# A change to a kernel

A Trainium2 kernel in Tile for eight cores. Each change is traced through the code before it is run; then its result is given, and at the end why.

## The inputs

From the reference program:

~~~python
D_MODEL = 1024
BATCH = 1
SEQ = 1024
DEPTH = 1
CHUNK = 64
N_META = 16
ATTN_HEADS = 8
ATTN_HEAD_DIM = 64
ATTN_WIDTH = ATTN_HEADS * ATTN_HEAD_DIM
Q_BLOCK = 128
SSM_WIDTH = 512
SSM_GROUP = 16
SSM_GROUPS = SSM_WIDTH // SSM_GROUP
SSM_STATE = 64
D_FF = 2816
CONV_WIDTH = 3
RMS_EPS = 1e-6
SPLITS = (ATTN_WIDTH, 2 * ATTN_WIDTH, 3 * ATTN_WIDTH, 3 * ATTN_WIDTH + ATTN_HEADS,
          3 * ATTN_WIDTH + ATTN_HEADS + SSM_WIDTH)
IN_WIDTH = 3 * ATTN_WIDTH + ATTN_HEADS + SSM_WIDTH + 2 * D_MODEL
kernel_name = "hybrid_fox_s5_convffn_meta"
_drawn_inputs = setup_float32
def setup_float32(seed: int = 0) -> dict:
    key = jax.random.key(0)
    ks = jax.random.split(key, 24)
    f32 = jnp.float32
    n = lambda k, shape, s: jax.random.normal(k, shape, f32) * s
    L = DEPTH
    log_dt = jax.random.uniform(ks[13], (L, SSM_GROUPS), f32, math.log(1e-3), math.log(1e-1))
    lam_im = jnp.broadcast_to(math.pi * jnp.arange(SSM_STATE, dtype=f32), (L, SSM_GROUPS, SSM_STATE))
    return {
        "x": jax.random.normal(ks[0], (BATCH, SEQ, D_MODEL), f32),
        "meta_tokens": n(ks[1], (N_META, D_MODEL), 1.0),
        "norm_mix_g": 1.0 + n(ks[2], (L, D_MODEL), 0.02),
        "w_in": n(ks[3], (L, D_MODEL, IN_WIDTH), D_MODEL ** -0.5),
        "b_forget": 2.0 + n(ks[4], (L, ATTN_HEADS), 0.5),
        "w_attn_out": n(ks[5], (L, ATTN_WIDTH, D_MODEL), ATTN_WIDTH ** -0.5),
        "ssm_lambda_re": -0.5 + n(ks[6], (L, SSM_GROUPS, SSM_STATE), 0.01),
        "ssm_lambda_im": lam_im + n(ks[7], (L, SSM_GROUPS, SSM_STATE), 0.01),
        "ssm_b_re": n(ks[8], (L, SSM_GROUPS, SSM_STATE, SSM_GROUP), (2 * SSM_GROUP) ** -0.5),
        "ssm_b_im": n(ks[9], (L, SSM_GROUPS, SSM_STATE, SSM_GROUP), (2 * SSM_GROUP) ** -0.5),
        "ssm_c_re": n(ks[10], (L, SSM_GROUPS, SSM_GROUP, SSM_STATE), SSM_STATE ** -0.5),
        "ssm_c_im": n(ks[11], (L, SSM_GROUPS, SSM_GROUP, SSM_STATE), SSM_STATE ** -0.5),
        "ssm_d": n(ks[12], (L, SSM_WIDTH), 1.0),
        "ssm_log_dt": log_dt,
        "w_glu": n(ks[14], (L, SSM_WIDTH, 2 * D_MODEL), SSM_WIDTH ** -0.5),
        "w_o": n(ks[15], (L, D_MODEL, D_MODEL), D_MODEL ** -0.5),
        "norm_ffn_g": 1.0 + n(ks[16], (L, D_MODEL), 0.02),
        "w_ffn_up": n(ks[17], (L, D_MODEL, 2 * D_FF), D_MODEL ** -0.5),
        "ffn_conv_w": n(ks[18], (L, CONV_WIDTH, 2 * D_FF), CONV_WIDTH ** -0.5),
        "ffn_conv_b": n(ks[19], (L, 2 * D_FF), 0.01),
        "w_ffn_down": n(ks[20], (L, D_FF, D_MODEL), D_FF ** -0.5),
        "norm_final_g": 1.0 + n(ks[21], (D_MODEL,), 0.02),
    }
def setup_float32(seed=0):
    import zlib
    import numpy as np
    out = dict(_drawn_inputs(seed))
    spreads = {}
    factors = {'norm_mix_g': 6.29,
     'ssm_lambda_re': 8.0,
     'ssm_lambda_im': 2.953,
     'ssm_b_re': 4.144,
     'ssm_b_im': 4.179,
     'ssm_c_re': 4.199,
     'ssm_c_im': 4.172,
     'ssm_log_dt': 3.037,
     'norm_ffn_g': 4.012,
     'ffn_conv_b': 8.0,
     'norm_final_g': 2.747}
    for name, (base, spread) in spreads.items():
        noise = np.random.default_rng([zlib.crc32(name.encode()), seed]).standard_normal(out[name].shape)
        drawn = base * np.exp(spread * noise) if base else spread * noise
        out[name] = __import__('jax').numpy.asarray(drawn.astype(out[name].dtype))
    for name, factor in factors.items():
        out[name] = (out[name] * factor).astype(out[name].dtype)
    return out
def setup_inputs():
    return {k: jnp.asarray(v).astype(jnp.bfloat16) for k, v in setup_float32(0).items()}
~~~

## The kernel

This version passes the check below.

~~~python
import math
from concourse import bass, mybir
from concourse.libnrt import PhysicalAddress, get_dma_mask_from_physical, logical_to_physical_core_id
from concourse.masks import make_identity
BF = mybir.dt.bfloat16
F32 = mybir.dt.float32
ACT = mybir.ActivationFunctionType
ALU = mybir.AluOpType
AX = mybir.AxisListType
D = 1024
L = 1040
NM = 16
KT = 8
CH4 = [(0, 272), (272, 256), (528, 256), (784, 256)]
NF = 22
NRING = 11
NRING2 = 11
EPS = 1e-6
MAGIC = 12582912.0
NEG = -1e30
TILES = [(128 * i, min(128, L - 128 * i)) for i in range(9)]
CH = [(0, 512), (512, 512), (1024, 16)]
R3 = [(0, 3), (3, 3), (6, 2)]
DEP = mybir.DependencyInfo(mybir.DependencyClass.Sync, mybir.DependencyReason.DATA)
def _ins(i):
    return getattr(i, 'ins', i)
def input_shard_spec():
    return {}
def kernel(tc, ins, outs):
    nc = tc.nc
    V, S, G, T, SY = nc.vector, nc.scalar, nc.gpsimd, nc.tensor, nc.sync
    pid = nc.partition_id()
    out = outs[0]
    from contextlib import ExitStack
    es = ExitStack()
    with es:
        sb = es.enter_context(tc.tile_pool(name="sb", bufs=1))
        cur = [sb]
        def tl(shape, dt, name, pool=None, **kw):
            return (pool or cur[0]).tile(shape, dt, name=name, **kw)
        kw = dict(allow_slow_non_contiguous=True)
        gx = tl([128, 2, 8, 130], BF, "gx")
        az = tl([128, 8, 130], BF, "az")
        xnT = tl([128, KT, L], BF, "xnT")
        def ovl(ap2, lo, n):
            a = ap2[:, lo : lo + n]
            return bass.AP(a.tensor, a.offset, [list(a.ap[0]), [128, 8], [1, n]])
        def a2a(dst, src, sem, acq):
            inc = cc.remote_dma_broadcast_einops(dst, src, remote_sem=sem, rearrange="R p S f -> S p R f")
            cc.wait_inc(sem, inc, acquire=[acq])
        ms = tc.manual_schedule()
        ms.__enter__()
        ident = tl([128, 128], BF, "ident")
        make_identity(nc, ident[:])
        ones_f = tl([128, 128], F32, "ones_f")
        V.memset(ones_f[:], 1.0)
        ones_b = tl([128, 128], BF, "ones_b")
        V.memset(ones_b[:], 1.0)
        tri = tl([128, 128], F32, "tri")
        G.affine_select(out=tri[:], in_=ones_f[:], pattern=[[1, 128]], compare_op=ALU.is_ge, fill=0.0, base=0, channel_multiplier=-1)
        zer = tl([128, 128], BF, "zer")
        V.memset(zer[:], 0.0)
        msk = tl([128, 128], BF, "msk")
        G.affine_select(out=msk[:], in_=zer[:], pattern=[[-1, 128]], compare_op=ALU.is_ge, fill=NEG, base=0, channel_multiplier=1)
        epsb = tl([128, 1], F32, "epsb")
        V.memset(epsb[:], EPS)
        idx = tl([128, 147], F32, "idx")
        G.iota(idx[:, 0:9], [[1, 9]], base=0, channel_multiplier=0, allow_small_or_imprecise_dtypes=True)
        G.iota(idx[:, 9:139], [[8, 130]], base=0, channel_multiplier=0, allow_small_or_imprecise_dtypes=True)
        G.iota(idx[:, 139:147], [[-1, 8]], base=7, channel_multiplier=0, allow_small_or_imprecise_dtypes=True)
        x = ins["x"][0]
        meta = ins["meta_tokens"]
        gmr = tl([8, 2, 128], BF, "gmr")
        S.dma_start(out=gmr[:, 0], in_=ins["norm_mix_g"].rearrange("o (k p) -> (o k) p", p=128))
        w_in = ins["w_in"][0].rearrange("(k p) n -> p k n", p=128)
        wall = tl([128, KT, 514], BF, "wall")
        V.memset(wall[:, :, 193:194], 0.0)
        SY.dma_start_transpose(out=xnT[:, :, 16:144], in_=x[0:128, :])
        SY.dma_start_transpose(out=xnT[:, :, 0:16], in_=meta[:, :])
        SY.dma_start_transpose(out=xnT[:, :, 144:272], in_=x[128:256, :])
        for lo, hi in ((256, 512), (512, 768), (768, 1024)):
            SY.dma_start_transpose(out=xnT[:, :, 16 + lo : 16 + hi], in_=x[lo:hi, :])
        for dst, base in ((0, 0), (64, 512), (128, 1024), (194, 1544)):
            S.dma_start(out=wall[:, :, dst : dst + 64], in_=w_in[:, :, bass.ds(pid * 64 + base, 64)])
        S.dma_start(out=wall[:, :, 192:193], in_=w_in[:, :, bass.ds(pid + 1536, 1)], **kw)
        lre = tl([128, 2], BF, "lre")
        lim = tl([128, 2], BF, "lim")
        ldt = tl([128, 2], BF, "ldt")
        bre = tl([128, 2, 16], BF, "bre")
        bim = tl([128, 2, 16], BF, "bim")
        cre = tl([32, 2, 64], BF, "cre")
        cim = tl([32, 2, 64], BF, "cim")
        g4 = bass.ds(pid * 4, 4)
        for h in range(2):
            src = ins["ssm_log_dt"][:, g4].rearrange("o (p g) -> o g p", g=2)[:, h, :]
            G.dma_start(out=ldt[64 * h : 64 * h + 64, :], in_=src.to_broadcast([64, 2]), **kw)
        G.dma_start(out=lre[:], in_=ins["ssm_lambda_re"][0, g4, :].rearrange("(p g) n -> (g n) p", g=2), **kw)
        G.dma_start(out=lim[:], in_=ins["ssm_lambda_im"][0, g4, :].rearrange("(p g) n -> (g n) p", g=2), **kw)
        G.dma_start(out=bre[:], in_=ins["ssm_b_re"][0, g4].rearrange("(p g) n c -> (g n) p c", g=2), **kw)
        G.dma_start(out=bim[:], in_=ins["ssm_b_im"][0, g4].rearrange("(p g) n c -> (g n) p c", g=2), **kw)
        for t, nm in ((cre, "ssm_c_re"), (cim, "ssm_c_im")):
            for p in range(2):
                src = ins[nm][0, bass.ds(pid * 4 + 2 * p, 2)].rearrange("g c n -> c g n")
                SY.dma_start(out=t[16 * p : 16 * p + 16], in_=src, **kw)
        bfg = tl([128, 1], BF, "bfg")
        SY.dma_start(out=bfg[:], in_=ins["b_forget"][:, bass.ds(pid, 1)].to_broadcast([128, 1]), **kw)
        dc1 = tl([32, 2], BF, "dc1")
        SY.dma_start(out=dc1[:], in_=ins["ssm_d"][0, bass.ds(pid * 64, 64)].rearrange("(p h) -> h p", p=2), **kw)
        for j in range(2):
            SY.dma_start(
                out=wall[:, :, 258 + 128 * j : 386 + 128 * j],
                in_=w_in[:, :, bass.ds(pid * 128 + 2056 + 1024 * j, 128)],
            )
        ms.__exit__(None, None, None)
        wat = tl([128, 4, D], BF, "wat")
        wgl = tl([128, 4, 2 * D], BF, "wgl")
        wo = tl([128, 8, D], BF, "wo")
        for h in range(2):
            SY.dma_start(out=wgl[:, 2 * h : 2 * h + 2], in_=ins["w_glu"][0, 256 * h : 256 * h + 256].rearrange("(k p) n -> p k n", p=128))
        SY.dma_start(out=wat[:], in_=ins["w_attn_out"][0].rearrange("(k p) n -> p k n", p=128))
        cvr = tl([44, 4, 128], BF, "cvr")
        SY.dma_start(out=cvr[:, 0:3], in_=ins["ffn_conv_w"][0].rearrange("j (f p) -> f j p", p=128))
        SY.dma_start(out=cvr[:, 3], in_=ins["ffn_conv_b"][0].rearrange("(f p) -> f p", p=128))
        SY.dma_start(out=gmr[:, 1], in_=ins["norm_ffn_g"].rearrange("o (k p) -> (o k) p", p=128))
        gl = tl([128, D], BF, "gl")
        SY.dma_start(out=gl[:], in_=ins["norm_final_g"].rearrange("(o d) -> o d", o=1).to_broadcast([128, D]), **kw)
        for h in range(2):
            SY.dma_start(out=wo[:, 4 * h : 4 * h + 4], in_=ins["w_o"][0, 512 * h : 512 * h + 512].rearrange("(k p) n -> p k n", p=128))
        rg = es.enter_context(tc.tile_pool(name="rg", bufs=NRING))
        w_up = ins["w_ffn_up"][0].rearrange("(k p) n -> p k n", p=128)
        sent = []
        def fetch(o, i):
            d = SY.dma_start(out=o, in_=i)
            if len(sent) >= 2:
                tc.add_manual_dep(_ins(d), _ins(sent[-2]).name, DEP)
            sent.append(d)
        order = []
        for g in range(NF // 2):
            order += [("u", g, 0), ("u", g, 1)] + ([("d", g - 1, 0)] if g else [])
        order.append(("d", NF // 2 - 1, 0))
        wt = {}
        def load(key, pool, name):
            kind, g, h = key
            w = wt[key] = pool.tile([128, 2048], BF, name=name)
            if kind == "u":
                fetch(w[:].rearrange("p (k n) -> p k n", k=KT), w_up[:, :, 2816 * h + 256 * g : 2816 * h + 256 * g + 256])
            else:
                fetch(w[:].rearrange("p (t n) -> p t n", t=2), ins["w_ffn_down"][0, 256 * g : 256 * g + 256, :].rearrange("(t p) n -> p t n", p=128))
        for key in order[0:NRING]:
            load(key, rg, "rg")
        psA = tc.tile_pool(name="psA", bufs=2, space=bass.MemoryType.PSUM)
        ps = psA.__enter__()
        def two():
            return ps.tile([128, 2, 512], F32, name="two")
        turn = [0]
        def one(dt=F32, w=512):
            turn[0] ^= 1
            return ps.tile([128, w], dt, name="pa" if turn[0] else "pb", bufs=1)
        def other(dt=F32, w=512):
            return ps.tile([128, w], dt, name="other")
        tm_cm = tc.tile_pool(name="tm", bufs=1)
        tm = tm_cm.__enter__()
        cur[0] = tm
        ms = tc.manual_schedule()
        ms.__enter__()
        def flat(t):
            return t[:].rearrange("a b c -> a (b c)")
        def bc(col, n):
            return col.unsqueeze(2).to_broadcast([col.shape[0], 2, n])
        NI = 147
        f2 = [128, 2]
        gmf = tl([128, KT, 2], BF, "gmf")
        lr, li, dt, aa, th, thn, u1, qa, qb, den, qre, qim = (
            tl(f2, F32, n) for n in "lr li dt aa th thn u1 qa qb den qre qim".split()
        )
        mag = tl([128, 2, NI], F32, "mag")
        ang = tl([128, 2, 2, NI], F32, "ang")
        angn = tl([128, 2, 2, NI], F32, "angn")
        sn = tl([128, 2, 2, NI], F32, "sn")
        sink = sn[:, 0, :, 9:139]
        cosk = sn[:, 1, :, 9:139]
        pw = tl([128, 2, 2, 17], F32, "pw")
        npw = tl([128, 2, 2, 17], F32, "npw")
        v1 = pw[:, 0, :, 1]
        bm = tl([128, 2, 2, 2, 16], F32, "bm")
        bmb = tl([128, 2, 2, 32], BF, "bmb")
        cm = tl([128, 2, 2, 2, 16], F32, "cm")
        tb = tl([128, 2, 2, 16], F32, "tb")
        cl = tl([128, 2, 2, 12, 32], BF, "cl")
        bv = tl([128, 2, 2, 8, 32], BF, "bv")
        tt1 = tl([128, 2, 9, 32], F32, "tt1")
        tt2 = tl([128, 2, 9, 32], F32, "tt2")
        q1 = tl([128, L], BF, "q1")
        k1 = tl([128, L], BF, "k1")
        q2 = tl([128, L], BF, "q2")
        k2 = tl([128, L], BF, "k2")
        rsB = tl([128, 1056], F32, "rsB")
        rsT = tl([32, 1056], F32, "rsT")
        rs = tl([128, 9], F32, "rs")
        va = tl([128, 9, 64], BF, "va")
        zf = tl([128, 9], F32, "zf")
        lf = tl([128, 9], F32, "lf")
        l1 = tl([128, 9], F32, "l1")
        bff = tl([128, 1], F32, "bff")
        rsU = tl([128, 260], F32, "rsU")
        ub = tl([128, 2, 260], BF, "ub")
        gt = tl([128, 2, L], BF, "gt")
        azs = tl([128, L], BF, "azs")
        w1 = tl([128, 2, 2, 2, 128], BF, "w1")
        w3 = tl([128, 2, 2, 128], BF, "w3")
        dcf = tl([128, 2], F32, "dcf")
        dgm = tl([128, 2, 128], BF, "dgm")
        st = tl([128, 2, 2, 131], BF, "st")
        xs = tl([128, 2, 260], F32, "xs")
        ya, yb, sa, sbt = (tl([128, 2, 130], F32, n) for n in "ya yb sa sbt".split())
        m1, m2, m3, m4 = ang[:, 0, :, 0:130], ang[:, 1, :, 0:130], angn[:, 0, :, 0:130], angn[:, 1, :, 0:130]
        inc_ = tl([128, 10], F32, "inc_")
        ncum = tl([128, 9], F32, "ncum")
        sp = tl([128, 9, 3], BF, "sp")
        nm = tl([128, 10], F32, "nm")
        dmy = tl([128, 1], F32, "dmy")
        dena = tl([128, 10], F32, "dena")
        xlT = sb.tile([128, 8, 130], BF, name="xlT")
        for t, v in ((rs, 1.0), (zf, 0.0), (bm, 0.0), (cm, 0.0)):
            V.memset(t[:], v)
        V.memset(cl[:, :, :, 0:3, :], 0.0)
        V.memset(rsB[0:32, L:1056], 1.0)
        V.memset(inc_[:, 0:1], 0.0)
        V.memset(st[:, :, :, 0:1], 0.0)
        V.memset(q1[64:67, :], 1.0)
        def gain(eng, lo, hi):
            eng.tensor_tensor(wall[:, :, lo:hi], wall[:, :, lo:hi], gmf[:, :, 1:2].to_broadcast([128, KT, hi - lo]), ALU.mult)
        sqs = {}
        def square(c, eng):
            c0, n = CH4[c]
            sqs[c] = tm.tile([128, KT, 272], BF, name="sq", bufs=2)
            a = xnT[:, :, c0 : c0 + n]
            if eng is S:
                S.activation(sqs[c][:, :, 0:n], a, ACT.Square)
            else:
                V.tensor_tensor(sqs[c][:, :, 0:n], a, a, ALU.mult)
        pqs = []
        def proj(c):
            c0, n = CH4[c]
            if c % 2 == 0:
                pqs.append(two())
            pq = pqs[-1][:, c % 2, 0:n]
            for k in range(KT):
                T.matmul(pq, lhsT=wall[:, k, 0:128], rhs=xnT[:, k, c0 : c0 + n], start=(k == 0), stop=(k == KT - 1))
        def ssq(c):
            c0, n = CH4[c]
            pn = (one, other)[c % 2]()
            for k in range(KT):
                T.matmul(pn[:, 0:n], lhsT=ones_b[:], rhs=sqs[c][:, k, 0:n], start=(k == 0), stop=(k == KT - 1))
            S.activation(rsB[:, c0 : c0 + n], pn[:, 0:n], ACT.Abs_reciprocal_sqrt, scale=1.0 / D, bias=epsb[:])
        def rcol(c):
            c0, n = CH4[c]
            a, e = (c0 + 31) // 32 * 32, (c0 + n + 31) // 32 * 32
            if c == 3:
                e = 1024
                V.transpose(rsT[:, 1024:1056], rsB[0:32, 1024:1056])
            V.transpose(rsT[:, a:e], rsB[0:32, a:e])
        qks = {}
        def qmul(c):
            c0, n = CH4[c]
            qks[c] = tm.tile([128, 272], F32, name="qk", bufs=4)
            V.tensor_tensor(qks[c][:, 0:n], pqs[c // 2][:, c % 2, 0:n], rsB[:, c0 : c0 + n], ALU.mult)
        def qcopy(c):
            c0, n = CH4[c]
            S.copy(q1[0:64, c0 : c0 + n], qks[c][0:64, 0:n])
            S.copy(k2[0:64, c0 : c0 + n], qks[c][64:128, 0:n])
        def qsplit(c, eng):
            c0, n = CH4[c]
            sl = slice(c0, c0 + n)
            eng.tensor_tensor(q2[0:64, sl], qks[c][0:64, 0:n], q1[0:64, sl], ALU.subtract)
            eng.tensor_copy(k2[64:128, sl], k2[0:64, sl])
            eng.tensor_tensor(k2[64:128, sl], qks[c][64:128, 0:n], k2[64:128, sl], ALU.subtract)
            eng.tensor_copy(k1[0:64, sl], k2[0:64, sl])
            eng.tensor_copy(q2[64:128, sl], q1[0:64, sl])
        def cpx(dst, m, a, pa, b, pb):
            A = a.rearrange("z p h c -> z p (h c)").unsqueeze(2).to_broadcast([128, 2, m, 32])
            B = b.rearrange("z p h c -> z p (h c)").unsqueeze(2).to_broadcast([128, 2, m, 32])
            G.tensor_tensor(tt1[:, :, 0:m, :], A, pa.unsqueeze(3).to_broadcast([128, 2, m, 32]), ALU.mult)
            G.tensor_tensor(tt2[:, :, 0:m, :], B, pb.unsqueeze(3).to_broadcast([128, 2, m, 32]), ALU.mult)
            G.tensor_tensor(dst, tt1[:, :, 0:m, :], tt2[:, :, 0:m, :], ALU.add)
        gq = []
        def gate_mm(j, c):
            c0, n = CH4[c]
            pg = ps.tile([128, 512], F32, name="pb", bufs=1)
            for k in range(KT):
                T.matmul(pg[:, 0:n], lhsT=wall[:, k, 258 + 128 * j : 386 + 128 * j], rhs=xnT[:, k, c0 : c0 + n], start=(k == 0), stop=(k == KT - 1))
            gq.append((j, c, pg))
        gss = {}
        def gate_mul(i):
            j, c, pg = gq[i]
            c0, n = CH4[c]
            gs = gss[i] = tm.tile([128, 272], F32, name="gs", bufs=2)
            V.tensor_tensor(gs[:, 0:n], pg[:, 0:n], rsB[:, c0 : c0 + n], ALU.mult)
        def gate_act(i):
            j, c, pg = gq[i]
            c0, n = CH4[c]
            S.activation(gt[:, j, c0 : c0 + n], gss[i][:, 0:n], ACT.Tanh, scale=0.5)
        pt = one(BF, 1024)
        T.transpose(pt[:, 0:8], gmr[:, 0], ident[0:8, 0:8])
        V.tensor_scalar(gmf[:, :, 0], pt[:, 0:8], 0.125, None, ALU.mult)
        V.tensor_copy(gmf[:, :, 1], pt[:, 0:8])
        S.activation(dt[:], ldt[:], ACT.Exp)
        wqk = wall[:, :, 0:128].rearrange("a k (h c) -> a k h c", h=2)
        V.tensor_tensor(wqk, wqk, gmf[:].unsqueeze(3).to_broadcast([128, KT, 2, 64]), ALU.mult)
        V.tensor_copy(lr[:], lre[:])
        V.tensor_copy(li[:], lim[:])
        V.tensor_tensor(aa[:], lr[:], dt[:], ALU.mult)
        V.scalar_tensor_tensor(th[:], li[:], 1.0 / (2.0 * math.pi), dt[:], ALU.mult, ALU.mult)
        V.tensor_scalar(thn[:], th[:], MAGIC, MAGIC, ALU.add, ALU.subtract)
        V.tensor_tensor(th[:], th[:], thn[:], ALU.subtract)
        for p in range(2):
            S.activation(mag[:, p, :], idx[:], ACT.Exp, scale=aa[:, p : p + 1])
        S.activation(dmy[:], epsb[:], ACT.Sin)
        square(0, V)
        proj(0)
        for p in range(2):
            for q in range(2):
                V.tensor_scalar(ang[:, q, p, :], idx[:], th[:, p : p + 1], 0.25 * q, ALU.mult, ALU.add)
        V.tensor_scalar(angn[:], ang[:], MAGIC, MAGIC, ALU.add, ALU.subtract)
        V.tensor_tensor(ang[:], ang[:], angn[:], ALU.subtract)
        S.activation(sn[:], ang[:], ACT.Sin, scale=6.283185)
        ssq(0)
        square(1, V)
        proj(1)
        V.tensor_tensor(qa[:], lr[:], lr[:], ALU.mult)
        V.tensor_tensor(qb[:], li[:], li[:], ALU.mult)
        V.tensor_tensor(den[:], qa[:], qb[:], ALU.add)
        V.reciprocal(den[:], den[:])
        gain(V, 128, 258)
        for q in range(2):
            G.tensor_tensor(pw[:, q, :, 0:9], mag[:, :, 0:9], sn[:, q, :, 0:9], ALU.mult)
            G.tensor_tensor(pw[:, q, :, 9:17], mag[:, :, 139:147], sn[:, q, :, 139:147], ALU.mult)
        G.tensor_scalar(npw[:], pw[:], -1.0, None, ALU.mult)
        V.tensor_scalar(u1[:], pw[:, 1, :, 1], -1.0, None, ALU.add)
        V.tensor_tensor(qa[:], u1[:], lr[:], ALU.mult)
        V.tensor_tensor(qb[:], v1, li[:], ALU.mult)
        V.tensor_tensor(qa[:], qa[:], qb[:], ALU.add)
        V.tensor_tensor(qre[:], qa[:], den[:], ALU.mult)
        V.tensor_tensor(qb[:], u1[:], li[:], ALU.mult)
        V.tensor_tensor(qa[:], v1, lr[:], ALU.mult)
        V.tensor_tensor(qa[:], qa[:], qb[:], ALU.subtract)
        V.tensor_tensor(qim[:], qa[:], den[:], ALU.mult)
        for q, (b0, b1, op) in enumerate(((bre, bim, ALU.subtract), (bim, bre, ALU.add))):
            V.tensor_tensor(tb[:, 0], b0[:], bc(qre[:], 16), ALU.mult)
            V.tensor_tensor(tb[:, 1], b1[:], bc(qim[:], 16), ALU.mult)
            for h in range(2):
                hs = slice(64 * h, 64 * h + 64)
                V.tensor_tensor(bm[hs, q, :, h, :], tb[hs, 0], tb[hs, 1], op)
        square(2, S)
        ssq(1)
        square(3, V)
        proj(2)
        for q, t in enumerate((cre, cim)):
            pt = (one, other)[q](BF, 1024)
            T.transpose(pt[:, 0:32], t[:].rearrange("a g n -> a (g n)"), ident[0:32, 0:32])
            for h in range(2):
                hs = slice(64 * h, 64 * h + 64)
                (S.copy if q else V.tensor_copy)(cm[hs, q, :, h, :], pt[hs, 0:32].rearrange("a (p c) -> a p c", p=2))
        ssq(2)
        proj(3)
        ssq(3)
        S.activation(l1[:, 0:1], epsb[:], ACT.Softplus)
        cpx(bv[:, 0], 8, bm[:, 0], pw[:, 1, :, 9:17], bm[:, 1], npw[:, 0, :, 9:17])
        cpx(bv[:, 1], 8, bm[:, 0], pw[:, 0, :, 9:17], bm[:, 1], pw[:, 1, :, 9:17])
        for i in range(4):
            G.tensor_copy(dcf[32 * i : 32 * i + 32], dc1[:])
        for p in range(2):
            G.tensor_scalar(dgm[:, p], ident[:], dcf[:, p : p + 1], None, ALU.mult)
        G.memset(az[0:1, 0, 0:1], 0.0)
        cc_cm = tc.collective(replica_groups=[list(range(8))], sems=3, shared_outs=[gx[:], az[:]])
        cc = cc_cm.__enter__()
        sems = list(cc.sems)
        pvs = []
        for t0, nt, mk in ((0, 5, one), (5, 4, other)):
            pv = mk()
            for i in range(t0, t0 + nt):
                p0, n = TILES[i]
                o = pv[0:n, 65 * (i - t0) : 65 * (i - t0) + 65]
                for k in range(KT):
                    T.matmul(o, lhsT=xnT[:, k, p0 : p0 + n], rhs=wall[:, k, 128:193], start=(k == 0), stop=(k == KT - 1))
            pvs.append((t0, nt, pv))
        vparts = []
        for t0, nt, pv in pvs:
            pvv = pv[:, 0 : 65 * nt].rearrange("a (c e) -> a c e", e=65)
            for n, a, b in ((128, 0, nt if t0 == 0 else 3),) + (((16, 3, 4),) if t0 else ()):
                vparts.append((n, pvv[0:n, a:b], slice(t0 + a, t0 + b), b - a))
        V.tensor_copy(bff[:], bfg[:])
        for c in range(4):
            rcol(c)
            qmul(c)
        for j in range(4):
            V.tensor_copy(rs[32 * j : 32 * j + 32, 0:8], rsT[:, 32 * j : 1024 : 128])
        V.tensor_copy(rs[0:16, 8:9], rsT[0:16, 1024:1025])
        for n, pz, ts, w in vparts:
            V.tensor_tensor(zf[0:n, ts], pz[:, :, 64], rs[0:n, ts], ALU.mult)
        V.tensor_scalar(zf[:], zf[:], bff[:], None, ALU.add)
        qcopy(0)
        S.activation(l1[:], zf[:], ACT.Softplus, scale=-1.0)
        for c in range(1, 4):
            qcopy(c)
        S.activation(dmy[:], epsb[:], ACT.Exp)
        for j in range(4):
            S.copy(rsU[32 * j : 32 * j + 32, :], rsB[32 * j : 32 * j + 32, j:L:4])
        gain(V, 258, 386)
        gain(G, 386, 514)
        cpx(cl[:, 0, :, 3:12, :], 9, cm[:, 0], pw[:, 1, :, 0:9], cm[:, 1], npw[:, 0, :, 0:9])
        qsplit(2, G)
        V.memset(zf[:], 0.0)
        V.tensor_scalar(zf[:, 0:8], l1[:, 0:8], -1.0, None, ALU.mult)
        V.tensor_scalar(zf[0:16, 8:9], l1[0:16, 8:9], -1.0, None, ALU.mult)
        qsplit(0, V)
        pu = ps.tile([128, 2, 512], F32, name="two")
        def umm(p):
            for k in range(KT):
                for j in range(4):
                    T.matmul(
                        pu[32 * j : 32 * j + 32, p, 0:260],
                        lhsT=wall[:, k, 194 + 32 * p : 226 + 32 * p],
                        rhs=xnT[:, k, j::4],
                        start=(k == 0),
                        stop=(k == KT - 1),
                        tile_position=(0, 32 * j),
                    )
        umm(0)
        pk = one()
        T.matmul(pk[:, 0:9], lhsT=tri[:], rhs=zf[:], start=True, stop=True)
        T.matmul(pk[:, 16:25], lhsT=ones_f[:], rhs=zf[:], start=True, stop=True)
        umm(1)
        V.tensor_tensor_scan(inc_[:, 1:10], ones_f[:, 0:9], pk[:, 16:25], 0.0, ALU.mult, ALU.add)
        V.scalar_tensor_tensor(ncum[:], inc_[:, 0:9], -1.0, pk[:, 0:9], ALU.mult, ALU.subtract)
        V.tensor_copy(sp[:, :, 0], ncum[:])
        for n, pz, ts, w in vparts[:1]:
            V.tensor_tensor(va[0:n, ts, :], pz[:, :, 0:64], rs[0:n, ts].unsqueeze(2).to_broadcast([n, w, 64]), ALU.mult)
        V.tensor_tensor(ncum[:], ncum[:], sp[:, :, 0], ALU.subtract)
        V.tensor_copy(sp[:, :, 1], ncum[:])
        for n, pz, ts, w in vparts[1:]:
            V.tensor_tensor(va[0:n, ts, :], pz[:, :, 0:64], rs[0:n, ts].unsqueeze(2).to_broadcast([n, w, 64]), ALU.mult)
        V.tensor_tensor(ncum[:], ncum[:], sp[:, :, 1], ALU.subtract)
        V.tensor_copy(sp[:, :, 2], ncum[:])
        V.tensor_tensor(ub[:], pu[:, 0:2, 0:260], rsU[:].unsqueeze(1).to_broadcast([128, 2, 260]), ALU.mult)
        V.tensor_copy(bmb[:].rearrange("a q p c -> a (q p c)"), bm[:].rearrange("a q p h c -> a (q p h c)"))
        pt = one(BF, 1024)
        for q in range(2):
            for p in range(2):
                for b in range(2):
                    o = 128 * (4 * q + 2 * p + b)
                    T.transpose(pt[:, o : o + 128], bv[:, q, p, 4 * b : 4 * b + 4, :].rearrange("a s c -> a (s c)"), ident[:])
        pr = two()
        px8 = one()
        prs = []
        for lo, tiles, o in ((0, range(0, 4), pr[:, 0]), (512, range(4, 8), pr[:, 1]), (1024, range(8, 9), px8[:])):
            for i in tiles:
                p0, n = TILES[i]
                T.matmul(o[64:67, p0 - lo : p0 - lo + n], lhsT=sp[0:n, i, :], rhs=ident[0:n, 0:n], start=True, stop=True)
            prs.append((lo, min(512, L - lo), o))
        for q, (lo, w, o) in enumerate(prs):
            S.copy(k1[64:67, lo : lo + w], o[64:67, 0:w])
        Ss, Ps, PTs, Os = {}, {}, {}, {}
        def scores(i):
            p0, n = TILES[i]
            w = p0 + n
            wt_ = min(w, 1024)
            pS = two()
            pX = None
            segs = [(flat(pS), c0, min(wt_, c0 + 512), 0) for c0 in range(0, wt_, 512)]
            if w > 1024:
                pX = ps.tile([128, 512], F32, name="pb", bufs=1)
                segs.append((pX, 1024, w, 1024))
            qs = slice(p0, w)
            for pt_, c0, c1, off in segs:
                dg = c1 == w
                o = pt_[0:n, c0 - off : c1 - off]
                T.matmul(o, lhsT=q2[:, qs], rhs=k2[:, c0:c1], start=True, stop=False)
                T.matmul(o, lhsT=q1[0:67, qs], rhs=k1[0:67, c0:c1], start=False, stop=not dg)
                if dg:
                    T.matmul(pt_[0:n, p0 - off : w - off], lhsT=ident[0:n, 0:n], rhs=msk[0:n, 0:n], start=False, stop=True)
            Ss[i] = (pS, pX, n, w, wt_)
        def mx(i):
            pS, pX, n, w, wt_ = Ss[i]
            a = nm[0:n, i : i + 1]
            V.tensor_reduce(a, flat(pS)[0:n, 0:wt_], AX.X, ALU.max, negate=True)
            if pX is not None:
                V.tensor_reduce(nm[0:n, 9:10], pX[0:n, 0 : w - 1024], AX.X, ALU.max, negate=True)
                V.tensor_tensor(a, a, nm[0:n, 9:10], ALU.min)
        def ex(i):
            pS, pX, n, w, wt_ = Ss[i]
            a = nm[0:n, i : i + 1]
            P = Ps[i] = tm.tile([128, L], BF, name="P", bufs=3)
            S.activation(P[0:n, 0:wt_], flat(pS)[0:n, 0:wt_], ACT.Exp, bias=a, accum_out=dena[0:n, i : i + 1])
            if pX is not None:
                S.activation(P[0:n, 1024:w], pX[0:n, 0 : w - 1024], ACT.Exp, bias=a, accum_out=dena[0:n, 9:10])
        def rec(i):
            n, w = Ss[i][2], Ss[i][3]
            d = dena[0:n, i : i + 1]
            if w > 1024:
                V.tensor_tensor(d, d, dena[0:n, 9:10], ALU.add)
            V.reciprocal(d, d)
        def tr(i):
            n = TILES[i][1]
            pT = ps.tile([128, 1024], BF, name="pa", bufs=1)
            for j in range(i + 1):
                k0, kn = TILES[j]
                T.transpose(pT[0:kn, n * j : n * j + n], Ps[i][0:n, k0 : k0 + kn], ident[0:n, 0:n])
            PT = PTs[i] = tm.tile([128, 1024], BF, name="PT", bufs=3)
            nb = min(i + 1, 8)
            S.copy(PT[:, 0 : n * nb], pT[:, 0 : n * nb])
            if i == 8:
                S.copy(PT[0:16, 128:144], pT[0:16, 128:144])
        def pv_(i):
            p0, n = TILES[i]
            pO = other()
            for j in range(i + 1):
                kn = TILES[j][1]
                T.matmul(pO[0:n, 0:64], lhsT=PTs[i][0:kn, n * j : n * j + n], rhs=va[0:kn, j, :], start=(j == 0), stop=(j == i))
            rec(i)
            Os[i] = tm.tile([128, 64], BF, name="ao", bufs=3)
            V.tensor_scalar(Os[i][0:n, :], pO[0:n, 0:64], dena[0:n, i : i + 1], 2.0, ALU.mult, ALU.mult)
        def tr2(i):
            p0, n = TILES[i]
            pO = other(BF, 1024)
            T.transpose(pO[0:64, 0:n], Os[i][0:n, :], ident[0:n, 0:n])
            V.tensor_copy(azs[0:64, p0 : p0 + n], pO[0:64, 0:n])
        def s5_px():
            for q in range(2):
                px = other()
                for p in range(2):
                    for b in range(2):
                        T.matmul(px[:, 130 * p : 130 * p + 130], lhsT=w1[:, q, p, b, :], rhs=ub[:, p, b::2], start=(b == 0), stop=(b == 1))
                S.copy(xs[:, q], px[:, 0:260])
        def s5_rot1():
            xre = xs[:, 0].rearrange("a (p k) -> a p k", p=2)
            xim = xs[:, 1].rearrange("a (p k) -> a p k", p=2)
            G.tensor_tensor(m1[:], xre, cosk, ALU.mult)
            G.tensor_tensor(m2[:], xim, sink, ALU.mult)
            G.tensor_tensor(ya[:], m1[:], m2[:], ALU.add)
            V.tensor_tensor(m3[:], xim, cosk, ALU.mult)
            V.tensor_tensor(m4[:], xre, sink, ALU.mult)
            V.tensor_tensor(yb[:], m3[:], m4[:], ALU.subtract)
        def s5_scan():
            for p in range(2):
                rho = mag[:, p, 8:9].to_broadcast([128, 130])
                V.tensor_tensor_scan(sa[:, p, :], rho, ya[:, p, :], 0.0, ALU.mult, ALU.add)
                V.tensor_tensor_scan(sbt[:, p, :], rho, yb[:, p, :], 0.0, ALU.mult, ALU.add)
            G.tensor_tensor(m1[:], sa[:], cosk, ALU.mult)
            G.tensor_tensor(m2[:], sbt[:], sink, ALU.mult)
            G.tensor_tensor(st[:, 0, :, 1:131], m1[:], m2[:], ALU.subtract)
            V.tensor_tensor(m3[:], sa[:], sink, ALU.mult)
            V.tensor_tensor(m4[:], sbt[:], cosk, ALU.mult)
            V.tensor_tensor(st[:, 1, :, 1:131], m3[:], m4[:], ALU.add)
        def s5_w3():
            p3 = other()
            for p in range(2):
                for d in range(2):
                    o = 128 * (2 * p + d)
                    if d == 0:
                        T.matmul(p3[:, o : o + 128], lhsT=ident[:], rhs=dgm[:, p, :], start=True, stop=False)
                    for q in range(2):
                        for i in range(4):
                            m0 = 3 + 4 * d - i
                            T.matmul(
                                p3[32 * i : 32 * i + 32, o : o + 128],
                                lhsT=bmb[:, q, p, :],
                                rhs=cl[:, q, p, m0 : m0 + 4, :].rearrange("a s c -> a (s c)"),
                                start=(q == 0 and d == 1),
                                stop=(q == 1),
                                tile_position=(0, 32 * i),
                            )
            S.copy(w3[:].rearrange("a p d c -> a (p d c)"), p3[:])
        yraw = []
        def s5_y(b3, nq):
                if not yraw:
                    yraw.append(tm.tile([128, 1088], F32, name="sq", bufs=2))
                py = other()
                for qi in range(b3, b3 + nq):
                    b, j = qi // 4, qi % 4
                    js = slice(32 * j, 32 * j + 32)
                    for q in range(2):
                        for p in range(2):
                            T.matmul(
                                py[64 + 32 * p : 96 + 32 * p, 130 * (qi - b3) : 130 * (qi - b3) + 130],
                                lhsT=cl[:, q, p, 4 + 4 * b + j, :], rhs=st[:, q, p, 0:130], start=(q == 0), stop=False, tile_position=(0, 64 + 32 * p),
                            )
                    for b2 in range(b + 1):
                        for p in range(2):
                            T.matmul(
                                py[64 + 32 * p : 96 + 32 * p, 130 * (qi - b3) : 130 * (qi - b3) + 130],
                                lhsT=w3[:, p, b - b2, js], rhs=ub[:, p, b2::2], start=False, stop=(b2 == b), tile_position=(0, 64 + 32 * p),
                            )
                return lambda: V.tensor_copy(yraw[0][64:128, 130 * b3 : 130 * (b3 + nq)], py[64:128, 0 : 130 * nq])
        NT = 9
        ok = lambda i: 0 <= i < NT
        gates = [(0, 2), (0, 3), (1, 0), (1, 1), (1, 2), (1, 3)]
        S.copy(w1[:].rearrange("a q p b m -> a (q p b m)"), pt[:])
        seq = [1, 0, 3, 4, 5, 6, 7, 8, 2]
        def at(f, t):
            if 0 <= t < NT:
                f(seq[t])
        scores(seq[0])
        mx(seq[0])
        ex(seq[0])
        gate_mm(0, 0)
        s5_px()
        scores(seq[1])
        mx(seq[1])
        gate_mul(0)
        gate_act(0)
        qsplit(1, V)
        gate_mm(0, 1)
        s5_rot1()
        cpx(cl[:, 1, :, 3:12, :], 9, cm[:, 0], npw[:, 0, :, 0:9], cm[:, 1], npw[:, 1, :, 0:9])
        qsplit(3, G)
        late = []
        def warm(n):
            w = ps.tile([128, 512], F32, name="pb", bufs=1)
            for i in range(n):
                T.matmul(w[:], lhsT=ident[:], rhs=wgl[:, 0, 0:512], start=True, stop=True)
        for t in range(NT + 3):
            if t > 0:
                at(ex, t)
            if t == 8:
                S.activation(dmy[:], epsb[:], ACT.Gelu_apprx_tanh)
            if t < 7:
                gate_mul(t + 1)
                gate_act(t + 1)
            if t > 0:
                at(scores, t + 1)
                at(mx, t + 1)
            for f in late:
                f()
            late = []
            if t < 6:
                gate_mm(*gates[t])
            at(tr, t - 1)
            if t in (8, 9):
                warm(1)
            at(pv_, t - 2)
            if t in (9, 10):
                warm(1)
            at(tr2, t - 3)
            if t == 11:
                warm(4)
            if t == 1:
                s5_scan()
                G.tensor_copy(xlT[:], xnT[:, :, bass.ds(pid * 128 + 14, 130)])
            if t == 3:
                s5_w3()
            if 4 <= t < 7:
                late.append(s5_y(*R3[t - 4]))
            if t == 7:
                inc = 0
                for j in range(2):
                    inc += cc.remote_dma_broadcast_einops(gx[:, j], ovl(gt[:, j], 14, 130), remote_sem=sems[0], rearrange="R p S f -> S p R f")
                cc.wait_inc(sems[0], inc, acquire=[gx[:]])
            if t == 9:
                S.activation(azs[64:128, :].rearrange("a (k q) -> a q k", q=8), yraw[0][64:128, 0:L].rearrange("a (q k) -> a q k", q=8), ACT.Gelu_apprx_tanh)
        a2a(az[64:128], ovl(azs[64:128, :], 14, 130), sems[1], az[64:128])
        a2a(az[0:64], ovl(azs[0:64, :], 14, 130), sems[2], az[0:64])
        cc_cm.__exit__(None, None, None)
        ms.__exit__(None, None, None)
        tm_cm.__exit__(None, None, None)
        psA.__exit__(None, None, None)
        cur[0] = es.enter_context(tc.tile_pool(name="lt", bufs=1, reuse_waits="tile"))
        fp = es.enter_context(tc.tile_pool(name="fp", bufs=3, reuse_waits="tile"))
        psB = es.enter_context(tc.tile_pool(name="psB", bufs=6, space=bass.MemoryType.PSUM, reuse_waits="tile"))
        def one(dt=F32, w=512):
            return psB.tile([128, w], dt, name="o")
        r2p = es.enter_context(tc.tile_pool(name="r2", bufs=NRING2, reuse_waits="tile"))
        ms = tc.manual_schedule()
        ms.__enter__()
        aa2 = tl([128, 4, 130], BF, "aa2")
        zz2 = tl([128, 4, 130], BF, "zz2")
        V.tensor_copy(zz2[0:64], az[64:128, 0::2, :])
        V.tensor_copy(zz2[64:128], az[64:128, 1::2, :])
        V.tensor_copy(aa2[0:64], az[0:64, 0::2, :])
        got = V.tensor_copy(aa2[64:128], az[0:64, 1::2, :])
        sent = [got, got]
        for key in order[NRING : NRING + NRING2]:
            load(key, r2p, "r2")
        rest = list(order[NRING + NRING2 :])
        def more(n):
            for i in range(n):
                if rest:
                    load(rest.pop(0), rg, "rg")
        mg = tl([128, 8, 130], BF, "mg")
        dm = tl([128, 4], F32, "dm")
        for m in range(8):
            pb = one()
            for half in (1, 0):
                for r in range(4):
                    c0 = D * half + 128 * m
                    T.matmul(pb[:, 130 + 130 * half : 260 + 130 * half], lhsT=wgl[:, r, c0 : c0 + 128], rhs=zz2[:, r, :], start=(r == 0), stop=(r == 3))
            for r in range(4):
                T.matmul(pb[:, 0:130], lhsT=wat[:, r, 128 * m : 128 * m + 128], rhs=aa2[:, r, :], start=(r == 0), stop=(r == 3))
            t3 = fp.tile([128, 130], BF, name="t3")
            ta = fp.tile([128, 130], F32, name="ta")
            tb2 = fp.tile([128, 130], F32, name="tb2")
            S.activation(t3[:], pb[:, 260:390], ACT.Tanh, scale=0.5)
            V.scalar_tensor_tensor(tb2[:], t3[:], 1.0, pb[:, 130:260], ALU.add, ALU.mult)
            V.scalar_tensor_tensor(ta[:], gx[:, 0, m, :], 1.0, pb[:, 0:130], ALU.add, ALU.mult)
            V.scalar_tensor_tensor(tb2[:], gx[:, 1, m, :], 1.0, tb2[:], ALU.add, ALU.mult)
            (G if m < 6 else V).tensor_tensor(mg[:, m, :], tb2[:], ta[:], ALU.add)
        S.activation(dm[:, 0:1], t3[:, 0:1], ACT.Abs_reciprocal_sqrt, scale=0.0, bias=epsb[:])
        cvf = tl([128, 4, 44], F32, "cvf")
        gff = tl([128, KT], F32, "gff")
        pt = one(BF, 1024)
        for j in range(4):
            T.transpose(pt[:, 44 * j : 44 * j + 44], cvr[:, j], ident[0:44, 0:44])
        T.transpose(pt[:, 176:184], gmr[:, 1], ident[0:8, 0:8])
        V.tensor_copy(cvf[:], pt[:, 0:176].rearrange("a (j f) -> a j f", j=4))
        V.tensor_copy(gff[:], pt[:, 176:184])
        h2 = tl([128, 8, 130], F32, "h2")
        sq = tl([128, 8, 130], BF, "sq2")
        hg = tl([128, 8, 130], BF, "hg")
        r2 = tl([128, 130], F32, "r2")
        xn2 = tl([128, 8, 130], BF, "xn2")
        hhi = tl([128, 8, 128], BF, "hhi")
        hlo = tl([128, 8, 128], BF, "hlo")
        pbs = {}
        def wo_mm(m, ks):
            if m not in pbs:
                pbs[m] = one()
            for k in ks:
                T.matmul(pbs[m][:, 0:130], lhsT=wo[:, k, 128 * m : 128 * m + 128], rhs=mg[:, k, :], start=(k == 0), stop=(k == KT - 1))
        def wo_out(m):
            V.scalar_tensor_tensor(h2[:, m, :], pbs[m][:, 0:130], 0.25, xlT[:, m, :], ALU.mult, ALU.add)
            S.activation(sq[:, m, :], h2[:, m, :], ACT.Square)
            S.copy(hhi[:, m, :], h2[:, m, 2:130])
            for j in [m - 1] + [m] * (m == 7):
                if j >= 0:
                    V.tensor_scalar(hg[:, j, :], h2[:, j, :], gff[:, j : j + 1], None, ALU.mult)
        for m in range(4):
            wo_mm(m, range(6))
        for m in range(4):
            wo_mm(m, (6, 7))
            wo_out(m)
        pn = one()
        def ssq2(m):
            T.matmul(pn[:, 0:130], lhsT=ones_b[:], rhs=sq[:, m, :], start=(m == 0), stop=(m == KT - 1))
        for m in range(4, 8):
            wo_mm(m, range(8))
            wo_out(m)
            ssq2(m - 4)
        for j in (0, 4):
            G.tensor_tensor(hlo[:, j : j + 4], h2[:, j : j + 4, 2:130], hhi[:, j : j + 4], ALU.subtract)
        og = wo
        cc = es.enter_context(tc.collective(replica_groups=[list(range(8))], sems=4, shared_outs=[og[:]]))
        sems = list(cc.sems)
        py = [psB.tile([128, 512], F32, name=f"py{c}", bufs=1) for c in range(2)]
        at = tl([128, NF, 128], BF, "at")
        NE = 3
        ups, sgs, cvs = {}, {}, {}
        def up(f, ks=range(KT), hs=(1, 0)):
            cs = slice(128 * (f % 2), 128 * (f % 2) + 128)
            if f not in ups:
                ups[f] = one()
            rhs = hg if f < NE else xn2
            for h in hs:
                w = wt["u", f // 2, h][:].rearrange("p (k n) -> p k n", k=KT)
                for k in ks:
                    T.matmul(ups[f][:, 130 * h : 130 * h + 130], lhsT=w[:, k, cs], rhs=rhs[:, k, :], start=(k == 0), stop=(k == KT - 1))
        def unit(f):
            u = fp.tile([128, 260], F32, name="un")
            V.tensor_tensor(
                u[:].rearrange("p (h n) -> p h n", h=2), ups[f][:, 0:260].rearrange("p (h n) -> p h n", h=2),
                r2[:].unsqueeze(1).to_broadcast([128, 2, 130]), ALU.mult,
            )
            ups[f] = u
        def conv(f):
            for h in (1, 0):
                o = ups[f][:, 130 * h : 130 * h + 130]
                fi = 22 * h + f
                c = cvs[f, h] = fp.tile([128, 128], F32, name=f"cv{h}")
                S.activation(c[:], o[:, 2:130], ACT.Identity, scale=cvf[:, 2, fi : fi + 1], bias=cvf[:, 3, fi : fi + 1])
            for j in (1, 0):
                for h in (1, 0):
                    fi = 22 * h + f
                    c = cvs[f, h]
                    V.scalar_tensor_tensor(c[:], ups[f][:, 130 * h + j : 130 * h + j + 128], cvf[:, j, fi : fi + 1], c[:], ALU.mult, ALU.add)
        def silu(f):
            sgs[f] = fp.tile([128, 128], F32, name="sg")
            S.activation(sgs[f][:], cvs[f, 1][:], ACT.Silu)
        def glu(f):
            V.tensor_tensor(at[:, f], sgs[f][:], cvs[f, 0][:], ALU.mult)
        def down(f):
            rw = wt["d", f // 2, 0][:].rearrange("p (t n) -> p t n", t=2)
            for c in range(2):
                T.matmul(py[c][:], lhsT=at[:, f], rhs=rw[:, f % 2, 512 * c : 512 * c + 512], start=False, stop=(f == NF - 1))
        up(0, hs=(1,))
        for m in range(4, 8):
            ssq2(m)
        S.activation(r2[:], pn[:, 0:130], ACT.Abs_reciprocal_sqrt, scale=1.0 / D, bias=epsb[:])
        S.activation(dm[:, 1:2], r2[:, 0:1], ACT.Silu)
        up(0, hs=(0,))
        up(1)
        up(2)
        def norm2(k):
            V.scalar_tensor_tensor(xn2[:, k, :], h2[:, k, :], gff[:, k : k + 1], r2[:], ALU.mult, ALU.mult)
        for k in range(4):
            norm2(k)
        unit(0)
        for k in range(4, 8):
            norm2(k)
        unit(1)
        conv(0)
        unit(2)
        conv(1)
        silu(0)
        glu(0)
        more(2)
        LAG = 5
        for f in range(2, NF + LAG):
            if NE <= f < NF:
                up(f)
                if f % 2:
                    more(2)
            if f < NF - 1:
                conv(f)
                silu(f - 1)
                glu(f - 1)
            if f == NF - 1:
                silu(f - 1)
                glu(f - 1)
                conv(f)
                silu(f)
                glu(f)
                S.activation(dm[:, 2:3], sgs[f][:, 0:1], ACT.Abs_reciprocal_sqrt, scale=0.0, bias=epsb[:])
            if f == 4:
                for m in range(8):
                    o = py[m // 4][:, 128 * (m % 4) : 128 * (m % 4) + 128]
                    T.matmul(o, lhsT=hhi[:, m, :], rhs=ident[:], start=(m % 4 == 0), stop=False)
                    T.matmul(o, lhsT=hlo[:, m, :], rhs=ident[:], start=False, stop=False)
            if f >= LAG:
                down(f - LAG)
                if (f - LAG) % 2:
                    more(1)
        fs = tl([128, 3], F32, "fs")
        fj = flat(hg)
        yg = flat(h2)
        def gmul(c):
            V.tensor_tensor(yg[:, 512 * c : 512 * c + 512], py[c][:], gl[:, 512 * c : 512 * c + 512], ALU.mult)
        def fsq(c):
            S.activation(fj[:, 512 * c : 512 * c + 512], py[c][:], ACT.Square, scale=1.0 / 32.0, accum_out=fs[:, c : c + 1])
        gmul(1)
        fsq(0)
        fsq(1)
        V.tensor_scalar(fs[:, 0:1], fs[:, 0:1], EPS, None, ALU.add)
        gmul(0)
        fr = fs[:, 2:3]
        S.activation(fr, fs[:, 1:2], ACT.Abs_reciprocal_sqrt, bias=fs[:, 0:1])
        CUT = 640
        V.tensor_scalar(og[:, 0, 0:CUT], yg[:, 0:CUT], fr, None, ALU.mult)
        S.activation(og[:, 0, CUT:D], yg[:, CUT:D], ACT.Copy, scale=fr)
        ms.__exit__(None, None, None)
        for arm in tc.SwitchCoreId([mybir.EngineType.Pool]):
            def path(rank):
                me, to = (logical_to_physical_core_id(arm.logical - arm.logical % 8 + r, arm.node_id_4, trn_type="TRN2") for r in (rank, 0))
                mask = get_dma_mask_from_physical(me, to)
                return PhysicalAddress.from_phys(to), mask, mask.bit_count()
            rank = arm.logical % 8
            to, mask, _ = path(rank)
            if rank:
                for c in range(2):
                    cs = slice(512 * c, 512 * c + 512)
                    cc.remote_dma(og[:, rank, cs], og[:, 0, cs], remote_sem=sems[2 * (rank // 4) + c], pid=to.pnc, routing_id=to.rid, dma_engine_mask=mask)
            else:
                cc.wait_entry_barrier(synchronizes=[og[:, 1:8]])
                for i in range(4):
                    h, c = i // 2, i % 2
                    inc = sum(path(r)[2] for r in range(max(4 * h, 1), 4 * h + 4))
                    cc.wait_inc(sems[i], inc, acquire=[og[:, max(4 * h, 1) : 4 * h + 4, 512 * c : 512 * c + 512]])
        outr = out[0].rearrange("(r p) d -> p r d", p=128)
        SY.dma_start(out=outr[:, 0], in_=og[:, 0])
        for h, c in ((0, 0), (1, 0), (0, 1), (1, 1)):
            r, cs = slice(max(4 * h, 1), 4 * h + 4), slice(512 * c, 512 * c + 512)
            SY.dma_start(out=outr[:, r, cs], in_=og[:, r, cs])
~~~

## The check

Each version is built for the chip and then run in the instruction-level simulator with its race detector on. The run must end, and the outputs must be finite and agree with the reference within bounds. A version can fail by a data race, a semaphore race, a deadlock, NaN or inf, wrong values, a read of memory that it has not written, or a refusal by the build. The simulator fills memory that was never written with NaN and refuses most reads of bytes that still belong to an earlier tile. Tile gives a tile its slot at its first write; tiles of one tag take their slots in the order in which the code first writes them, while other ready work may be reordered; a deadlock over slots is found when the kernel is built.

## Change 1, to the kernel above

~~~diff
--- before.py
+++ after.py
@@ -508,9 +508,10 @@
                 T.transpose(pT[0:kn, n * j : n * j + n], Ps[i][0:n, k0 : k0 + kn], ident[0:n, 0:n])
             PT = PTs[i] = tm.tile([128, 1024], BF, name="PT", bufs=3)
             nb = min(i + 1, 8)
-            S.copy(PT[:, 0 : n * nb], pT[:, 0 : n * nb])
+            cp = V.tensor_copy if i in seq[7:] else S.copy
+            cp(PT[:, 0 : n * nb], pT[:, 0 : n * nb])
             if i == 8:
-                S.copy(PT[0:16, 128:144], pT[0:16, 128:144])
+                cp(PT[0:16, 128:144], pT[0:16, 128:144])
         def pv_(i):
             p0, n = TILES[i]
             pO = other()
@@ -546,6 +547,7 @@
                 rho = mag[:, p, 8:9].to_broadcast([128, 130])
                 V.tensor_tensor_scan(sa[:, p, :], rho, ya[:, p, :], 0.0, ALU.mult, ALU.add)
                 V.tensor_tensor_scan(sbt[:, p, :], rho, yb[:, p, :], 0.0, ALU.mult, ALU.add)
+        def s5_rot2():
             G.tensor_tensor(m1[:], sa[:], cosk, ALU.mult)
             G.tensor_tensor(m2[:], sbt[:], sink, ALU.mult)
             G.tensor_tensor(st[:, 0, :, 1:131], m1[:], m2[:], ALU.subtract)
@@ -609,12 +611,13 @@
         mx(seq[1])
         gate_mul(0)
         gate_act(0)
+        gate_mm(0, 1)
         qsplit(1, V)
-        gate_mm(0, 1)
+        gate_mul(1)
+        gate_act(1)
         s5_rot1()
         cpx(cl[:, 1, :, 3:12, :], 9, cm[:, 0], npw[:, 0, :, 0:9], cm[:, 1], npw[:, 1, :, 0:9])
         qsplit(3, G)
-        late = []
         def warm(n):
             w = ps.tile([128, 512], F32, name="pb", bufs=1)
             for i in range(n):
@@ -624,15 +627,19 @@
                 at(ex, t)
             if t == 8:
                 S.activation(dmy[:], epsb[:], ACT.Gelu_apprx_tanh)
-            if t < 7:
-                gate_mul(t + 1)
-                gate_act(t + 1)
             if t > 0:
                 at(scores, t + 1)
                 at(mx, t + 1)
-            for f in late:
-                f()
-            late = []
+                if t < 7:
+                    gate_mul(t + 1)
+                    gate_act(t + 1)
+            if t == 1:
+                s5_scan()
+                G.tensor_copy(xlT[:], xnT[:, :, bass.ds(pid * 128 + 14, 130)])
+            if t == 2:
+                s5_rot2()
+            if 5 <= t < 8:
+                s5_y(*R3[t - 5])()
             if t < 6:
                 gate_mm(*gates[t])
             at(tr, t - 1)
@@ -644,13 +651,8 @@
             at(tr2, t - 3)
             if t == 11:
                 warm(4)
-            if t == 1:
-                s5_scan()
-                G.tensor_copy(xlT[:], xnT[:, :, bass.ds(pid * 128 + 14, 130)])
             if t == 3:
                 s5_w3()
-            if 4 <= t < 7:
-                late.append(s5_y(*R3[t - 4]))
             if t == 7:
                 inc = 0
                 for j in range(2):
~~~

### Trace

1. The hunks, in order.
 - `tr`: the PT copies for `seq[7:]` = tiles 8 and 2 move from ScalarE to VectorE (`pT` in PSUM tag "pa", `PT` in SBUF).
 - `s5_scan`: its second half becomes `s5_rot2` (`m1`..`m4`, `sa`, `sbt`, `st`).
 - Before the loop: `gate_mm(0, 1)` goes ahead of `qsplit(1, V)`, and `gate_mul(1)`, `gate_act(1)` are added (PSUM tag "pb", bufs=1; tag "gs", bufs=2). `late = []` goes.
 - Loop head: `gate_mul(t + 1)` and `gate_act(t + 1)` move from before `scores`/`mx` to after them, under `t > 0`. The `late` calls go, `s5_scan` and the `xlT` copy come earlier in t=1, `s5_rot2` runs at t=2, and `s5_y(*R3[t - 5])()` runs at t=5..7 with its copy at once.
 - Loop tail: the old `s5_scan`, `xlT` and `late.append` lines go.

2. PT copies. `V.tensor_copy` reads bf16 from PSUM and writes bf16 to SBUF. The Trainium skill's PSUM page lets VectorE read any dtype at an element-aligned address; the narrow-write limit concerns writes into PSUM, not this SBUF output. For tile 8, n=16 and nb=8, so `PT[:, 0:128]` is copied, then `PT[0:16, 128:144]`; for tile 2, n=128 and nb=3, so 384 columns. Both sources are written by the transposes in the same call. `seq` is defined before the first call of `tr` at loop run time. This closes.

3. The split of `s5_scan`. `sa` and `sbt` are written at t=1 by `V.tensor_tensor_scan`, which reads `ya` and `yb` from `s5_rot1`, called before the loop. `s5_rot2` at t=2 reads them and writes `st[:, 0, :, 1:131]` and `st[:, 1, :, 1:131]`; column 0 was set by the earlier memset. Does anything overwrite `m1`..`m4` in between? They alias `ang`/`angn`, and no printed line between t=1 and t=2 uses those. The first reader of `st` is `s5_y`, now at t=5. Closes.

4. `s5_y` timing. R3[0] runs at t=5, R3[1] at t=6, R3[2] at t=7. `w3` is written at t=3, `cl[:, 1]` by the `cpx` before the loop, and `ub` much earlier. `yraw` receives columns 0:390, 390:780 and 780:1040 at t=5, 6 and 7; the Gelu at t=9 reads 0:1040. The PSUM tile `py` comes from "other" (bufs=2) and is copied out immediately, before `pv_` and `tr2` take further "other" tiles, each of which is read in the same call. Removing `late` loses no call. Closes.

5. Gate indices. `gq[0]` is (0,0), `gq[1]` is (0,1), and `gate_mm(*gates[t])` at t=0..5 appends `gq[2]`..`gq[7]`. The multiplies are 0 and 1 before the loop, then t=1..6 give `gate_mul(2)`..`gate_mul(7)`. Each index is appended one trip before it is used, and all eight are covered. "gs" has two slots and each is read by the `gate_act` that follows. No index is missed, so the count is right; what remains is the order on "pb".

6. Tag "pb" has one slot. Its users in the loop are `gate_mm`, `warm`, and in `scores`: `if w > 1024: pX = ps.tile([128, 512], F32, name="pb", bufs=1)`. Which trip takes that branch? `w = p0 + n`; only tile 8, (1024, 16), gives w=1040. `seq = [1, 0, 3, 4, 5, 6, 7, 8, 2]`, so tile 8 is `seq[7]`, called by `at(scores, t + 1)` at t=6.

7. Before the loop: `gate_mm(0, 0)` writes pb, `gate_mul(0)` reads it, `gate_mm(0, 1)` writes, `gate_mul(1)` reads. At t=0 `gate_mm(0, 2)` fills pb. At t=1 `scores(3)` has w=512 and takes only "two", then `mx(3)`, `gate_mul(2)` frees pb, and `gate_mm(0, 3)` takes it. The trips to t=5 behave likewise: at t=5 `scores(7)` has w=1024, which is not above 1024, `gate_mul(6)` reads pb, and `gate_mm(1, 3)` leaves `gq[7]` in pb.

8. Trip t=6, in code order: `ex(seq[6])`; `scores(8)`, whose third segment writes `pX`; `mx(8)`, with `V.tensor_reduce(nm[0:n, 9:10], pX[0:n, 0 : w - 1024], ...)`; and only then `gate_mul(7)`, with `V.tensor_tensor(gs[:, 0:n], pg[:, 0:n], rsB..., ALU.mult)` on the tile still in pb. The first write of `pX` needs the only pb slot. That slot is released after the last reader of `gq[7]`'s `pg`, which is `gate_mul(7)`.

9. Can `gate_mul(7)` run ahead? On VectorE it stands behind `mx(8)`. `mx(8)` waits for TensorE's matmuls into `pX`; those wait for the pb release; the release waits for `gate_mul(7)`. VectorE's queue is strict FIFO by the Trainium skill's TensorE page, so the ring is closed if the code order is kept: `mx(8)` → `pX` matmul → release of `pg` → `gate_mul(7)` → behind `mx(8)`. By data alone, `gate_mul(7)` is ready and could be hoisted if other ready work were reordered. This region, however, lies between `ms = tc.manual_schedule()`, `ms.__enter__()` and the later `ms.__exit__`; the body of `manual_schedule` is not printed, but the name and the hand-interleaved order point to the code order being kept. In the earlier version `gate_mul(t + 1)` stood before `scores`, so at t=6 pb was emptied before `pX` asked for it. Under a kept order the failure is certain and met at slot allocation.

10. The remaining pb users: `warm` at t=8 and later follows `ex(8)` at t=7, the last reader of `pX`, so it adds no ring. For "two", `scores` at t+1 takes the slot whose last reader is an `ex` called before it, e.g. at t=6 `scores(8)` uses the slot of `seq[5]`, read at t=5. For "pa", each `tr` copies out within its call. No other fault appears.

11. Weighing: arithmetic, operands and indices hold, and no unordered access was found. The one fault is the ring over the single "pb" slot at t=6 between `scores(8)`/`mx(8)` and `gate_mul(7)`. The forecast is a deadlock over the slot found when the kernel is built; the only doubt is whether the scheduler may hoist `gate_mul(7)`.

Verdict before the run: it deadlocks (chance of passing: 7 in 100).

### Result

The version deadlocked.

~~~text
concourse.bass_interp.DeadlockException: Deadlock detected!
Tile pb_996 (needed by I-1001, InstMatmult from kernel.py::478) is waiting for a slot of tag 'pb' (without tag= or offset=, a tile's tag is its name) of pool 'psA' (bufs=1); all of that tag's slots are held by pb_963.
If the tiles on a line above must be live at the same time, raise bufs= for their tag or give some of them another tag.
Core 0, ins I-1002, InstMatmult from kernel.py::479 deadlocked waiting for instruction I-1001, InstMatmult from kernel.py::478 to start in instruction I-1002
Core 0, ins I-1003, InstMatmult from kernel.py::481 deadlocked waiting for instruction I-1002, InstMatmult from kernel.py::479 to start in instruction I-1003
Core 0, ins I-1005, InstTensorReduce from kernel.py::488 deadlocked waiting for instruction I-1003, InstMatmult from kernel.py::481 to complete in instruction I-1005
Core 0, ins I-1006, InstTensorTensor from kernel.py::489 deadlocked waiting for instruction I-1005, InstTensorReduce from kernel.py::488 to complete in instruction I-1006
Core 0, ins I-1008, InstTensorTensor from kernel.py::298 deadlocked waiting for instruction I-1006, InstTensorTensor from kernel.py::489 to start in instruction I-1008
Core 0, ins I-1009, InstActivation from kernel.py::302 deadlocked waiting for instruction I-1008, InstTensorTensor from kernel.py::298 to complete in instruction I-1009
Core 0, ins I-1011, InstMatmult from kernel.py::586 deadlocked waiting for instruction I-1003, InstMatmult from kernel.py::481 to start in instruction I-1011
Core 0, ins I-1012, InstMatmult from kernel.py::586 deadlocked waiting for instruction I-1011, InstMatmult from kernel.py::586 to start in instruction I-1012
Core 0, ins I-1013, InstMatmult from kernel.py::586 deadlocked waiting for instruction I-1012, InstMatmult from kernel.py::586 to start in instruction I-1013
Core 0, ins I-1013, InstMatmult from kernel.py::586 deadlocked waiting for instruction
~~~

## Trying a fix

Steps 8 and 9 found it: `pb_996`, needed by I-1001 at line 478, is `pX`; `pb_963` is the `pg` that `gate_mul(7)` reads, likely I-1008 at line 298, behind I-1005 and I-1006. Only that multiply need come before `mx(8)`, and ahead of `scores(8)` it does; the printed tags already fill all eight PSUM banks.

~~~diff
--- before.py
+++ after.py
@@ -628,9 +628,12 @@
             if t == 8:
                 S.activation(dmy[:], epsb[:], ACT.Gelu_apprx_tanh)
+            if t == 6:
+                gate_mul(t + 1)
             if t > 0:
                 at(scores, t + 1)
                 at(mx, t + 1)
                 if t < 7:
-                    gate_mul(t + 1)
+                    if t < 6:
+                        gate_mul(t + 1)
                     gate_act(t + 1)
             if t == 1:
~~~

At t=6 `gate_mul(7)` now reads `pb` before `scores(8)` asks for it, so the slot can be released without `mx(8)`. Trips 1 to 5 keep the new order, and every gate index is still multiplied once. The `gs` tile is read by `gate_act(7)` in the same trip. The moved `s5_y` calls and the VectorE copies of `PT` have not run yet and could hide a second fault, but their tiles are read in the call that writes them. Chance of passing: 93 in 100.

The patched version passed the check.

The pass confirms that emptying "pb" before `scores(8)` opens the ring, and the moved `s5_y` calls and VectorE `PT` copies pass along with it, though no run tested them alone. Of their tiles only `py` and `pT` are read in the call that writes them: `pv_` reads `PT` one trip after `tr`, and the Gelu at t=9 reads `yraw`. The patch cures the fault; it was not run on a chip. It gives up the change's later place for one multiply, `gate_mul(7)`, while `gate_act(7)` keeps its new place. No other printed place needs the same mend.

## Why change 1 failed

The deciding rule, stated by the message and the check text: a tile whose tag has no free slot gets one only once a holder of that tag is released. The code adds that this release needs a VectorE instruction placed after one that needs the new tile. In the passing kernel `gate_mul(t + 1)` stood before `scores`, which emptied "pb" before any `pX` asked for it.

On a chip. The build stops while the instructions are being ordered, so no program exists and nothing reaches a chip.

The trace in hindsight. The forecast was right. Steps 6 to 9 decided it, and they hold. Step 9 left open whether `manual_schedule` keeps the code order; the deadlock shows that the multiply was not hoisted past `mx(8)`. Step 10's "No other fault appears" fits the pass of the patched version, which keeps the moved PT copies, `s5_rot2` and `s5_y`.

To carry over. When the last read of a tile is moved later in manually ordered code, check each trip for another first write under the same tag, between the old and new place, that needs that tile's slot (with bufs=1 every one does), including conditional ones such as `if w > 1024`, and whether the read now queues behind an instruction needing that new tile.
